# A change to a kernel

A Trainium2 kernel in raw Bass. Each change is traced through the code before it is run; then its result is given, and at the end why.

## The inputs

From the reference program:

~~~python
D_MODEL = 1024
BATCH = 1
SEQ = 256
DEPTH = 2
DEC_BATCH = 8
DEC_SEQ = 1
PAST_LEN = 2048
PAGE_SIZE = 128
N_EVEN = (DEPTH + 1) // 2
N_ODD = DEPTH // 2
ALPHA = (2 * DEPTH) ** 0.25
BETA = (8 * DEPTH) ** -0.25
LN_EPS = 1e-5
MIX_WIDTH = D_MODEL
A_HEADS = 4
A_DK = 128
A_DV = 128
A_WIDTH = A_HEADS * A_DV
A_CHUNK = 64
B_WIDTH = MIX_WIDTH - A_WIDTH
POOL_SIZES = (2, 4, 8, 16)
B_GROUPS = len(POOL_SIZES)
B_GW = B_WIDTH // B_GROUPS
POOL_CTX = max(POOL_SIZES) - 1
IN_A_WIDTH = 2 * A_HEADS * A_DK + 2 * A_WIDTH + B_WIDTH
C_HEADS = 16
C_KV_HEADS = 2
C_GROUP = C_HEADS // C_KV_HEADS
C_HD = 64
WINDOW = 128
C_SCALE = C_HD ** -0.5
IN_C_WIDTH = (C_HEADS + 2 * C_KV_HEADS) * C_HD
N_MEM = 256
M_HEADS = 4
M_HD = D_MODEL // M_HEADS
M_SCALE = M_HD ** -0.5
PEER_HEADS = 8
N_KEYS = 128
N_EXPERTS = N_KEYS * N_KEYS
PEER_DQ = 256
PEER_TOPK = 16
PEER_BLOCK = 128
kernel_name = 'hybrid_hgrn2_pool_swa_peer_step'
F32 = jnp.float32
~~~

The reference program's inputs, by name, type and shape:

~~~text
x_prompt: float32 [1, 256, 1024]
x_sample: float32 [8, 1, 1024]
mem_prompt: float32 [1, 256, 1024]
state_hgrn: float32 [1, 8, 4, 128, 128]
state_pool: float32 [1, 8, 15, 512]
cache_swa_k: float32 [1, 8, 128, 2, 64]
cache_swa_v: float32 [1, 8, 128, 2, 64]
cache_mem_k: float32 [2, 8, 256, 4, 256]
cache_mem_v: float32 [2, 8, 256, 4, 256]
w_in_a: float32 [1, 1024, 2560]
hgrn_gamma: float32 [2, 512]
hgrn_norm_g: float32 [1, 512]
pool_w: float32 [1, 4, 128, 128]
pool_scale: float32 [1, 512]
w_out_a: float32 [1, 1024, 1024]
w_in_c: float32 [1, 1024, 1280]
attn_sinks: float32 [1, 16]
w_out_c: float32 [1, 1024, 1024]
mem_wq: float32 [2, 1024, 1024]
mem_wkv: float32 [2, 1024, 2048]
mem_wo: float32 [2, 1024, 1024]
peer_wq: float32 [2, 1024, 2048]
peer_subkeys: float32 [2, 8, 2, 128, 128]
peer_u: float32 [2, 16384, 1024]
peer_v: float32 [2, 16384, 1024]
ln_g: float32 [2, 3, 1024]
ln_b: float32 [2, 3, 1024]
~~~

## The kernel

This version passes the check below. Parts that the changes do not touch are left out, as marked.

~~~python
from contextlib import ExitStack
import concourse.bass as bass
from concourse import mybir
F32 = mybir.dt.float32
F32R = mybir.dt.float32r
F16 = mybir.dt.float16
U32 = mybir.dt.uint32
ALU = mybir.AluOpType
ACT = mybir.ActivationFunctionType
AX = mybir.AxisListType.X
P = 128
D = 1024
DC = D // P
TP = 256
TS = 8
T = TP + TS
TX = T + 2
LAYERS = 2
ALPHA = float((2 * LAYERS) ** 0.25)
# ... lines 20 to 22 left out
CHUNK = 64
LEVELS = tuple(1 << i for i in range(6))
POOL_SIZES = (2, 4, 8, 16)
CTX = 15
KV = 2
# ... lines 28 to 30 left out
MHD = 256
NMEM = 256
PH = 8
TOPK = 16
NKEYS = 128
LOWEST = -3.0e38
SLOTS = 4
# ... lines 38 to 46 left out
        step = Step(nc, io, top)
# ... lines 48 to 61 left out
class Step:
    def __init__(self, nc, io, top):
        self.nc, self.io = nc, io
        self.sb = lambda name, shape, dt=F32, ctx=top: ctx.enter_context(nc.sbuf_tensor(name, shape, dt))
        self.ring, self.ring_lo = self.pair("slab_ring", [P, SLOTS, D], "slab_ring_lo", [P, SLOTS, DC, P])
# ... lines 67 to 69 left out
        self.operand_at = (nc.sbuf_base + 31) // 32 * 32
        self.own, operand_hi = self.pair("sample_own_rows", [P, DC * T], "operand_hi", [P, DC, T])
        self.mixed, operand_lo = self.pair("mixed_T", [P, DC, T], "operand_lo", [P, DC, T])
# ... lines 73 to 78 stand in the diff
        self.product_done = nc.alloc_semaphore("projection_product_done")
        self.slab_hi_ready = nc.alloc_semaphore("projection_slab_hi_ready")
        self.slab_lo_ready = [nc.alloc_semaphore(f"projection_slab_lo{g}_ready") for g in range(2)]
        self.half_product_done = nc.alloc_semaphore("projection_half_product_done")
        self.split_number = {}
        self.mixed_split = (None, None)
        self.u_split = nc.alloc_semaphore("u_half_slab_split")
        self.u_product = nc.alloc_semaphore("u_half_product_done")
        self.v_split = nc.alloc_semaphore("v_half_slab_split")
        self.stored = nc.alloc_semaphore("outputs_stored")
        self.constants_ready = nc.alloc_semaphore("constants_ready")
        self.vector_done = nc.alloc_semaphore("vector_instruction_done")
        self.scalar_done = nc.alloc_semaphore("scalar_instruction_done")
        self.gpsimd_done = nc.alloc_semaphore("gpsimd_instruction_done")
# ... lines 93 to 95 left out
        self.hidden = nc.dram_tensor("decoded_hidden", (P, NKEYS * TS), F32, kind="Internal").ap()
        self.slabs = []
        kinds = {"projection": 0, "u": 0, "v": 0}
        for layer in range(LAYERS):
# ... lines 100 to 106 left out
        self.used = 0
        self.loaded = 0
    def pair(self, name, shape, name_r, shape_r, ctx=None):
        address = (self.nc.sbuf_base + 31) // 32 * 32
        one = self.sb(name, shape, ctx=ctx) if ctx else self.sb(name, shape)
        return one, self.nc.alloc_sbuf_tensor_at(name_r, shape_r, F32R, offset=address)
# ... lines 113 to 124 left out
    def sem(self, name):
        s = self.nc.alloc_semaphore(name)
        self.layer_sems.append(s)
        return s
    def link(self, engine, name, instruction, wait=True):
        sem = {"vector": self.vector_done, "scalar": self.scalar_done, "gpsimd": self.gpsimd_done}[name]
        self.count[name] += 1
        instruction.then_inc(sem, 1)
        if wait:
            engine.wait_ge(sem, self.count[name])
# ... lines 135 to 137 left out
    def slot_free(self, sp, n):
        if n < SLOTS:
            return
# ... lines 141 to 148 stand in the diff
            self.slot_free(sp, n)
            sp.dma_start(self.ring[:, n % SLOTS, :], src[k]).then_inc(self.slab_ready[n % SLOTS], 16)
        self.loaded = max(self.loaded, min(end, len(self.slabs)))
    def wait_slab(self, engine, n):
        engine.wait_ge(self.slab_ready[n % SLOTS], 16 * (n // SLOTS + 1))
    def slab(self, n):
        return self.ring[:, n % SLOTS, :].rearrange("p (c m) -> p c m", c=DC)
    def product_count(self, n):
        assert self.slabs[n][0] == "projection"
        return self.slabs[n][1] + 1
    def open_attention(self, layer, ctx):
        self.attention_at = (self.nc.sbuf_base + 31) // 32 * 32
        self.q = self.sb(f"query_T{layer}", [P, DC, T], ctx=ctx)
        self.mem_k = self.sb(f"mem_k_T{layer}", [P, DC, NMEM], ctx=ctx)
        self.mem_v = self.sb(f"mem_v{layer}", [P, NMEM // P, D], ctx=ctx)
    def open_caches(self, layer, ctx):
        self.cache = [self.sb(f"cache_k_T{layer}", [P, TS, DC, NMEM], ctx=ctx),
                      self.sb(f"cache_v{layer}", [P, TS, NMEM // P, D], ctx=ctx)]
# ... lines 167 to 172 left out
    def load_values(self, sp, layer, b, part):
        sp.dma_start(self.cache[1][:, b], self.io["cache_v"][layer, b]).then_inc(self.values_loaded[part], 16)
    def store_result(self):
        nc, io = self.nc, self.io
# ... lines 177 to 194 left out
def split_low(step, engine, n, halves):
    nc, k = step.nc, step.split_number[n]
    for g in halves:
        cs = slice(g * HC, (g + 1) * HC)
        engine.wait_ge(step.slab_hi_ready, 2 * k + g + 1)
        (nc.gpsimd if engine is nc.gpsimd else nc.vector).tensor_tensor(
            step.ring_lo[:, n % SLOTS, cs], step.slab(n)[:, cs], step.slab_hi[:, (k + 1) % 2, cs].bitcast(F32),
            ALU.subtract).then_inc(step.slab_lo_ready[g], 1)
def slabs_split(step, pool, n, halves=(0,)):
    for g in halves:
        pool.wait_ge(step.slab_lo_ready[g], step.split_number[n] + 1)
def product(step, pe, n, bank, s_part=None, operand=None, width=T, between=None, s_from=0, s_ahead=None):
    nc, k = step.nc, step.split_number[n]
    xh, xl = operand or step.operand
    wh, wl = step.slab_hi[:, (k + 1) % 2], step.ring_lo[:, n % SLOTS]
# ... lines 210 to 219 left out
        last = nc.tensor.matmul(out, wl[:, c, :], xh[:, c, :], start=False, stop=(c == DC - 1))
# ... lines 221 to 227 left out
class Fold:
    def __init__(self, step, layer, which, count, room, split=0, chunks=0, operand=None, first_bank=3, mixed=(None, None)):
        self.operand, self.first_bank = operand or step.operand, first_bank
        self.mixed_written, self.ahead_split = mixed
        self.step, self.layer, self.which, self.count, self.split, self.chunks = step, layer, which, count, split, chunks
        self.base = step.used
# ... lines 234 to 237 left out
        part = lambda n, k: room[:, n * T:(n + k) * T]
# ... lines 239 to 266 left out
        step, nc = self.step, self.step.nc
# ... lines 268 to 292 left out
    def scalar(self, act, result, scale, after, before_last=None):
        step, nc = self.step, self.step.nc
        hi = step.operand[0]
        if not self.split:
            split_high(step, act, self.base)
        for c in range(self.chunks, DC):
            if self.mixed_written is not None:
                act.wait_ge(self.mixed_written, 2 * c + 2)
            nc.scalar.activation(hi[:, c, :], step.mixed[:, c, :], ACT.Copy).then_inc(self.mixed_hi, 1)
# ... lines 302 to 305 left out
        for j in range(DC):
            split_high(step, act, self.base + j + 2)
            act.wait_ge(self.res, j + 1)
            nc.scalar.activation(step.later[:, 0, j, 0:T], step.x[:, j, :], ACT.Identity,
                                 scale=self.g(j)).then_inc(self.scaled_hi, 1)
# ... lines 311 to 313 left out
        def columns(k):
            act.wait_ge(step.product_done, step.product_count(self.query + k))
            nc.scalar.activation(self.columns[:, k, :], step.ps[:, self.bank(k), T:TX], ACT.Copy,
                                 scale=scale).then_inc(self.cols, 1)
# ... lines 318 to 349 left out
    def vector(self, dve, result, scale, after, ready=None):
        step, nc = self.step, self.step.nc
        hi, lo = step.operand
# ... lines 353 to 412 left out
    def gpsimd(self, pool):
        step, nc = self.step, self.step.nc
        x = step.x
        for j in range(DC + self.count):
            if j >= self.split:
                split_low(step, pool, self.base + j, (0,))
            c = j - 2
            if 1 <= c < DC - 1:
                pool.wait_ge(self.res, c + 1)
                if c >= 2:
                    pool.wait_ge(self.added, c - 1)
                nc.gpsimd.tensor_tensor(self.total, self.total if c >= 2 else x[:, 0, :], x[:, c, :],
                                        ALU.add).then_inc(self.added, 1)
        slabs_split(step, pool, self.query + self.count - 1)
# ... lines 427 to 429 left out
def attention_to_peer_query(step, layer, block):
    nc, io, ps = step.nc, step.io, step.ps
    L = f"_{layer}"
# ... lines 433 to 435 left out
    first = Fold(step, layer, 0, DC, cv[:].rearrange("p b m d -> p (b m d)"), 2, CHUNKS_AHEAD if layer % 2 else 0,
# ... lines 437 to 439 left out
    step.big = at("expert_activations", [P, NKEYS, T], 0)
# ... lines 441 to 445 left out
    hi = at("cross_operand_hi", [P, DC, T], keys_at, F32R)
    lo = step.operand[1]
# ... lines 448 to 452 left out
    scale = MHD ** -0.5
    nothing = lambda n: None
# ... lines 455 to 459 left out
    with ExitStack() as c1:
        room = step.squares[:].rearrange("p c t -> p (c t)")[:, 0:2 * D]
        two = (step.split_number[second.base] + 1) % 2
# ... lines 463 to 531 left out
        s_hi = step.sem("u_hi_ready" + L)
# ... lines 533 to 753 left out
        self.step, self.base, self.mem, self.bank_of = step, base, mem, bank
# ... lines 755 to 774 left out
        step, nc = self.step, self.step.nc
# ... lines 776 to 783 left out
        step, nc = self.step, self.step.nc
# ... lines 785 to 788 left out
def hgrn_pool_mixer(step, layer):
    nc, io, ps = step.nc, step.io, step.ps
    H4 = HEADS_A
    NP, NS = H4 * TP, H4 * TS
    base = step.used
    with ExitStack() as ctx:
# ... lines 795 to 821 left out
        NB = 3
# ... lines 823 to 839 left out
        def difference(dve, i):
            if i >= NB:
                dve.wait_ge(s_pd, 2 + i - NB + 1)
            half = LEVELS[i]
# ... lines 844 to 867 left out
        with ExitStack() as c1, nc.Block("mixer_in", no_gpsimd_drain=True) as block:
# ... lines 869 to 872 left out
            s_cp = step.sem("chunk_copied")
# ... lines 874 to 919 left out
            def _(pe):
                def first_product():
                    wh, wl = step.slab_hi[:, 1], step.ring_lo[:, base % SLOTS]
# ... lines 923 to 1064 left out
        base = step.used
        with ExitStack() as c1, nc.Block("mixer_attention", no_gpsimd_drain=True) as block:
# ... lines 1067 to 1340 left out
            def _(dve):
# ... lines 1342 to 1386 left out
                first = tiles(kd)[:, :, 0, :]
# ... lines 1388 to 1428 left out
CHUNKS_AHEAD = 6
def window_mixer(step, layer, block):
    nc, io, ps = step.nc, step.io, step.ps
    base = step.used
    with ExitStack() as ctx:
# ... lines 1434 to 1447 left out
        PAIRS = TS * KV
# ... lines 1449 to 1453 left out
        with ExitStack():
            s_cp = step.sem("window_chunk_copied")
# ... lines 1456 to 1501 left out
        base = step.used
        with ExitStack() as c1:
# ... lines 1504 to 1533 left out
            s_xc = step.sem("window_mixed_chunk_hi_ready")
# ... lines 1535 to 1781 left out
def peer(step, layer, block, query):
    nc, io, ps = step.nc, step.io, step.ps
    L = f"_{layer}"
    with ExitStack() as ctx:
        step.sb("room_of_expert_activations" + L, [P, NKEYS, T], ctx=ctx)
        big = step.big
# ... lines 1788 to 1799 left out
        over, step.layer_sems = step.layer_sems, []
# ... lines 1801 to 1812 left out
def peer_up(step, layer, block, big, qT, scratch, query_part, row_index, row_gate, ahead):
    nc, io, ps = step.nc, step.io, step.ps
    L = f"_{layer}"
    base = step.used
    ub = step.slabs[base][1]
    query, keys_ready, s_xl, s_hi, first_hi = query_part
# ... lines 1819 to 1829 left out
    NB = 3
    GBANKS = 5
    iota = ps[:, 7, 0:P]
    with ExitStack() as c1:
        step.sb("room_of_u_hi" + L, [P, 4, HC, P], ctx=c1)
        hi, first_v_lo = ahead[2:4]
# ... lines 1836 to 1863 left out
        s_wh = step.sem("first_w_hi_ready" + L)
        wh, wl = ahead[0:2]
# ... lines 1866 to 1880 left out
        def _(pool):
            def split(i, s, first=False):
                for g in range(2):
                    pool.wait_ge(s_hi, 2 * (SLOTS * i + s) + g + 1)
                    buf = (2 * s + g) % 4
                    part = first_hi if first and s < 2 else hi
# ... lines 1887 to 1896 left out
        def _(pe):
# ... lines 1898 to 1918 left out
            def up(i, s, first):
# ... lines 1920 to 1924 left out
                part = first_hi if first and s < 2 else hi
                bank = ps[:, s % 2, 0:T]
                for g in range(2):
                    pe.wait_ge(step.u_split, 2 * (ub + SLOTS * i + s) + g + 1)
                    buf = (2 * s + g) % 4
# ... lines 1930 to 1977 left out
        def _(act):
            def high(i, s, g):
                if g == 0:
                    act.wait_ge(step.slab_ready[s], ready(i))
                act.wait_ge(step.u_product, half_done(SLOTS * i + s - 2, g))
                buf = (2 * s + g) % 4
                nc.scalar.activation(hi[:, buf], step.slab(s)[:, g * HC:(g + 1) * HC, :], ACT.Copy).then_inc(s_hi, 1)
# ... lines 1985 to 2024 left out
            for n in range(PLAIN, NKEYS):
# ... lines 2026 to 2037 left out
                if n == NKEYS - 2:
                    act.wait_ge(s_ga, GROUPS)
                    nc.scalar.activation(wh[:], big[:, 0, 0:TP], ACT.Copy).then_inc(s_wh, 1)
                    step.wait_slab(act, base + NKEYS)
                    for g in range(2):
                        nc.scalar.activation(hi[:, g], step.slab(v_slot)[:, chunks_of(g), :], ACT.Copy).then_inc(s_vh, 1)
        @block.vector
        def _(dve):
            link = lambda ins, wait=True: step.link(dve, "vector", ins, wait)
            rest = take(2 * PH * P).rearrange("p (k n) -> p k n", n=P)
# ... lines 2048 to 2053 left out
            part = take(PH * TOPK, U32).rearrange("p (h n) -> p h n", h=PH)
            partf = take(PH * TOPK).rearrange("p (h n) -> p h n", h=PH)
            cand2 = rest.rearrange("p k n -> p (k n)").rearrange("p (h n) -> p h n", h=PH)
            def route(t, heads, score, chosen):
# ... lines 2058 to 2107 left out
                nc.vector.tensor_copy(partf[:, 0, 0:1], part[:, 0, 0:1]).then_inc(s_rt, 1)
# ... lines 2109 to 2117 left out
            for t, (w, heads) in enumerate(((pick[:, 0, 2, :], PH), (pick[:, 1, 2, :], PH), (pick_s[:, 2, :], 1))):
# ... lines 2119 to 2123 left out
                nc.vector.tensor_tensor(w, w, d.unsqueeze(2).to_broadcast([P, heads, TOPK]), ALU.mult).then_inc(s_w, 1)
# ... lines 2125 to 2174 left out
            for n in range(PLAIN, NKEYS):
                gated = GROUP * groups_before(n)
                if gated:
                    dve.wait_ge(s_g, n + 1)
                    nc.vector.tensor_tensor(big[:, n, 0:gated], gelu_part[:, (n - FIRST_GATED) % 2, 0:gated],
                                            big[:, n, 0:gated], ALU.mult).then_inc(s_wm, 1)
# ... lines 2181 to 2186 left out
                if n == NKEYS - 2:
                    dve.wait_ge(s_wh, 1)
                    nc.vector.tensor_tensor(wl[:], big[:, 0, 0:TP], wh[:].bitcast(F32), ALU.subtract)
                    for g in range(2):
                        dve.wait_ge(s_vh, g + 1)
                        nc.vector.tensor_tensor(first_v_lo[:, chunks_of(g), :], step.slab(v_slot)[:, chunks_of(g), :],
                                                hi[:, g].bitcast(F32), ALU.subtract).then_inc(step.v_split, 1)
    step.used += NKEYS
# ... lines 2195 to 2206 stand in the diff
    room = step.squares[:].rearrange("p c t -> p (c t)")
    dense = room[:, 0:NKEYS * TS]
    own = room[:, 1536:1536 + NG * 32].rearrange("p (j n) -> p j n", n=32)
# ... lines 2210 to 2213 left out
                       room[:, 2062 + 20 * t:2063 + 20 * t], room[:, 2063 + 20 * t:2064 + 20 * t])
    flat = big[:].rearrange("p n t -> p (n t)")
    z = [flat[:, 0:D], flat[:, D:2 * D], flat[0:TS, 2 * D:3 * D]]
# ... lines 2217 to 2223 stand in the diff
        w_at = (nc.sbuf_base + 31) // 32 * 32
        wh = step.sb("w_hi" + L, [P, 2, TP], F32R, ctx=c1)
        wl = step.sb("w_lo" + L, [P, 2, TP], F32R, ctx=c1)
        v_at = step.operand_at + (w_at - step.operand_at) % SAME_PLACE
# ... lines 2228 to 2234 stand in the diff
        s_dense = step.sem("decoded_hidden_copied" + L)
        s_out = step.sem("decoded_hidden_stored" + L)
        s_hid = step.sem("decoded_hidden_gathered" + L)
# ... lines 2238 to 2244 left out
        s_ys = step.sem("decoded_output_ready" + L)
        s_xt = step.sem("x_tokens_transposed" + L)
        s_xc = step.sem("x_tokens_copied" + L)
        s_std = step.sem("decoded_deviation_ready" + L)
        s_var = step.sem("decoded_variance_ready" + L)
        def token_round(r):
            t, g = r // 2, r % 2
            a, b = TOKEN_TILES[t]
# ... lines 2253 to 2270 stand in the diff
        @block.gpsimd
        def _(pool):
            pool.wait_ge(step.v_split, 2 * vb + 2)
# ... lines 2274 to 2280 left out
            pool.wait_ge(step.u_product, 2 * (step.slabs[base - 1][1] + 1))
            fetch(1)
            fetch(3)
            pool.wait_ge(s_y, 2)
# ... lines 2285 to 2288 left out
                nc.gpsimd.indirect_dma_start(hidden[:, j:j + 1], None, hidden_of,
                                             bass.IndirectOffsetOnAxis(row_index[:, 1, j:j + 1], 0)).then_inc(s_hid, 16)
            pool.wait_ge(s_val, 1)
# ... lines 2292 to 2312 stand in the diff
                    nc.scalar.activation(dense.rearrange("p (n t) -> p n t", t=TS), big[:, :, TP:T],
                                         ACT.Copy).then_inc(s_dense, 1)
                if n == SUM_FROM:
                    act.wait_ge(s_val, NG // NB)
                    for g in range(2):
                        nc.scalar.activation(got[:, 0, g * HALF:(g + 1) * HALF], ps[:, 6 + g, :], ACT.Copy).then_inc(s_part, 1)
                for r in range(6):
                    if n == TOKENS_AT[r] + 1:
# ... lines 2321 to 2350 stand in the diff
                                         axis=AX).then_inc(s_tab, 1)
                if n == OWN_AT:
                    dve.wait_ge(s_hid, 16 * NG)
# ... lines 2354 to 2357 left out
                    nc.vector.tensor_tensor(own[:, :, 0:TS], hidden.unsqueeze(2).to_broadcast([P, NG, TS]),
                                            token_of.unsqueeze(1).to_broadcast([P, NG, TS]), ALU.mult).then_inc(s_own, 1)
                if n == SUM_FROM + 5:
                    dve.wait_ge(s_xc, 6)
                    dve.wait_ge(s_ys, 1)
                    link = lambda ins: step.link(dve, "vector", ins)
# ... lines 2364 to 2392 stand in the diff
                        v_hi, v_lo, w_hi, w_lo = first_hi[:, half], first_lo[:, half], ahead[0][:], ahead[1][:]
                    else:
                        v_hi, v_lo, w_hi, w_lo = hi[:, buf, :], lo[:, buf, :], wh[:, b, :], wl[:, b, :]
                    for t in range(2):
# ... lines 2397 to 2404 stand in the diff
                    for q in range(NB):
                        if g == 0:
                            pe.wait_ge(s_got[q], 16 * (m + 1))
                        last = nc.tensor.matmul(ps[32 * q:32 * q + 32, 6 + g, :], own[:, NB * m + q, :],
                                                got[:, q, g * HALF:(g + 1) * HALF], start=(m == 0), stop=(m == NG // NB - 1))
                last.then_inc(s_val, 1)
            def add_groups():
                pe.wait_ge(s_part, 2)
                for g in range(2):
                    last = nc.tensor.matmul(ps[0:TS, (4, 6)[g], :], group_of, got[:, 0, g * HALF:(g + 1) * HALF],
                                            start=True, stop=True)
                last.then_inc(s_ys, 1)
            def token_transposes(r):
                t, g, a, b = token_round(r)
                if r:
                    pe.wait_ge(s_xc, r)
# ... lines 2421 to 2448 stand in the diff
                        last = nc.tensor.matmul(bank, wh[:, b, ts], lo[:, buf, :], start=False, stop=(n == NKEYS - 1))
                        if n == NKEYS - 1:
                            last.then_inc(norm.tile_done, 1)
            norm.tensor(pe)
    step.used += NKEYS
KEEP_BUSY = 14
TOKEN_TILES = ((0, P), (P, TP), (TP, T))
class TokenNorm:
    FIRST_BANK = 4
    def __init__(self, step, layer, z, small, next_slab):
        self.step, self.layer, self.z, self.small, self.next_slab = step, layer, z, small, next_slab
        self.sub = layer * 3 + 2
        HALF = D // 2
        self.halves = [slice(g * HALF, (g + 1) * HALF) for g in range(2)]
        L = f"_{layer}"
# ... lines 2464 to 2467 left out
        self.sums = step.sem("residual_half_ready" + L)
# ... lines 2469 to 2487 left out
        step = self.step
# ... lines 2489 to 2493 left out
    def vector(self, dve):
        step, nc, z = self.step, self.step.nc, self.z
        xh, xl = step.operand
        link = lambda ins: step.link(dve, "vector", ins)
        def residual(t):
# ... lines 2499 to 2506 stand in the diff
                dve.wait_ge(self.sums, 2 * t + g + 1)
                last = nc.vector.bn_stats(stats[:, 6 * g:6 * g + 6], z[t][:, self.halves[g]])
# ... lines 2509 to 2522 left out
        nc.vector.tensor_scalar(z[1][:, self.halves[0]], z[1][:, self.halves[0]], mv[:, 0:1], std, ALU.subtract,
                                ALU.mult).then_inc(self.normed_v, 1)
        def low(c):
            dve.wait_ge(self.hi_a, c + 1)
            nc.vector.tensor_tensor(xl[:, 2 * c + 1, :], step.x[:, 2 * c + 1, :], xh[:, 2 * c + 1, :].bitcast(F32),
                                    ALU.subtract).then_inc(self.lo_v, 1)
        for c in range(DC // 2):
            j = 2 * c + 1
            dve.wait_ge(self.turned, j + 1)
            nc.vector.tensor_scalar(step.x[:, j, :], self.bank(j), self.g(j), self.b(j), ALU.mult, ALU.add).then_inc(self.xv, 1)
# ... lines 2533 to 2539 left out
    def tensor(self, pe):
        step, nc, z = self.step, self.step.nc, self.z
# ... lines 2542 to 2556 left out
        pe.wait_ge(self.sums, 4)
# ... lines 2558 to 2569 left out
        wh, wl = step.slab_hi[:, (k + 1) % 2], step.ring_lo[:, n % SLOTS]
# ... lines 2571 to 2582 left out
    def scalar(self, act):
        step, nc, z = self.step, self.step.nc, self.z
# ... lines 2585 to 2589 left out
        def normed(t, halves):
            stats, mv, std, shift = self.small(t)
            act.wait_ge(self.shift, t + 1)
            for g in halves:
                half = z[t][:, self.halves[g]]
                nc.scalar.activation(half, half, ACT.Identity, scale=std, bias=shift).then_inc(self.normed_a, 1)
# ... lines 2596 to 2603 left out
        for c in range(DC // 2):
            j = 2 * c
            act.wait_ge(self.turned, j + 1)
            nc.scalar.activation(step.x[:, j, :], self.bank(j), ACT.Identity, scale=self.g(j), bias=self.b(j)).then_inc(self.xa, 1)
# ... lines 2608 to 2620 stand in the diff
                                    ALU.subtract).then_inc(self.lo_p, 1)
        pool.wait_ge(self.lo_p, DC // 2)
_PROJ_COUNTS = (20 + 16 + 8 + 8 + 8 + 16, 12 + 16 + 8 + 8 + 8 + 16)
_OUTS = {
# ... lines 2625 to 2629 left out
    "mem_k_out": (LAYERS, P, DC, NMEM), "mem_v_out": (LAYERS, P, NMEM // P, D),
# ... lines 2631 to 2653 left out
def kernel(**inputs):
# ... lines 2655 to 2660 left out
    def slabs(w):
# ... lines 2662 to 2677 left out
    part = [w[:, i * 512:(i + 1) * 512] for i in (0, 1, 3, 2, 4)]
    first = (part, [wc[:, :nq]] + dup)
    outs = (a["w_out_a"][0], a["w_out_c"][0])
    cols = []
    for layer in range(LAYERS):
# ... lines 2683 to 2700 left out
    io = {k: nc.dram_tensor(f"in_{k}", v.shape, F32, kind="ExternalInput").ap() for k, v in arrays.items()}
    for k, shape in _OUTS.items():
        io[k] = nc.dram_tensor(f"out_{k}", shape, F32, kind="ExternalOutput").ap()
# ... lines 2704 to 2721 left out
~~~

## The check

Each version is built for the chip and then run in the instruction-level simulator with its race detector on. The run must end, and the outputs must be finite and agree with the reference within bounds. A version can fail by a data race, a semaphore race, a deadlock, NaN or inf, wrong values, a read of memory that it has not written, or a refusal by the build. The simulator fills memory that was never written with NaN and refuses most reads of bytes that still belong to an earlier tile.

## Change 1, to the kernel above

~~~diff
--- before.py
+++ after.py
@@ -73,6 +73,7 @@
         self.operand = (operand_hi, operand_lo)
         self.operand_end = nc.sbuf_base
         self.later = None
+        self.squares_at = (nc.sbuf_base + 31) // 32 * 32
         self.squares, self.slab_hi = self.pair("squares", [P, DC, T], "slab_hi", [P, 2, DC, P])
         self.ps = top.enter_context(nc.psum_tensor("banks", [P, 8, 512], F32))
         self.slab_ready = [nc.alloc_semaphore(f"slab_ready{s}") for s in range(SLOTS)]
@@ -141,8 +142,10 @@
         kind, k = self.slabs[n - SLOTS][:2]
         if kind == "projection":
             sp.wait_ge(self.product_done, k + 1)
+        elif kind == "u":
+            sp.wait_ge(self.u_product, 2 * (k + 1))
         else:
-            sp.wait_ge(self.u_product if kind == "u" else self.v_split, 2 * (k + 1))
+            sp.wait_ge(self.v_split, 2 * (k // NKEYS * SINGLES + single(k % NKEYS) + 1))
     def load_until(self, sp, end):
         for n in range(self.loaded, min(end, len(self.slabs))):
             _, _, src, k = self.slabs[n]
@@ -2195,12 +2198,30 @@
     return s_g, s_wm
 FIRST_GATED = next(n for n in range(NKEYS) if groups_before(n))
 SAME_PLACE = 512
-OWN_AT, VALUES_AT, SUM_FROM, UNROLLED = 10, (12, 18), 22, 32
+OWN_AT, VALUES_AT, SUM_FROM = 10, (12, 18), 22
+DECODED_STD_AT, DECODED_NORM_AT = 30, 31
+PAIRS_FROM, PAIRS_END = 32, 124
+PAIRS = (PAIRS_END - PAIRS_FROM) // SLOTS
+SINGLES = NKEYS - 2 * PAIRS
+def in_pair(n):
+    return PAIRS_FROM <= n < PAIRS_END and n % SLOTS < 2
+def single(n):
+    assert not in_pair(n)
+    if n < PAIRS_FROM:
+        return n
+    if n >= PAIRS_END:
+        return n - 2 * PAIRS
+    return n - 2 * ((n - PAIRS_FROM) // SLOTS + 1)
+ACT_OF = {"a11": 0, "a12": 1, "a22": 2, "s3": 3, "s1": 4, "s2": 5, "s4": 6}
+VAL_OF = {"t1": 0, "t3": 1, "t2": 2, "t4": 3, "b11": 4, "b21": 5, "b22": 6}
+PAIR_PRODUCTS = (("a11", "b11", 4), ("a12", "b21", 0), ("s4", "b22", 1), ("s1", "t1", 5), ("s3", "t3", 7), ("s2", "t2", 6),
+                 ("a22", "t4", 2))
+PER_PAIR = len(PAIR_PRODUCTS)
 def peer_down(step, layer, block, big, row_index, row_gate, ahead, s_read, s_gated, over):
     nc, io, ps = step.nc, step.io, step.ps
     L = f"_{layer}"
     base = step.used
-    vb = step.slabs[base][1]
+    vb = layer * SINGLES
     HALF = D // 2
     NG = TOPK // 2
     NB = 4
@@ -2217,7 +2238,9 @@
     FREED = -(-3 * D // T)
     TOKENS_AT = (13, 16, 19, 21, 23, 25)
     norm = TokenNorm(step, layer, z, small, base + NKEYS if layer + 1 < LAYERS else None)
+    big_at = step.attention_at
     with ExitStack() as c1:
+        got_at = (nc.sbuf_base + 31) // 32 * 32
         got = step.sb("gathered_rows" + L, [P, NB, D], ctx=c1)
         first_hi = ahead[2][:, 0:2].rearrange("p b c m -> p (b c m)")
         first_lo = ahead[3][:].rearrange("p c m -> p (c m)")
@@ -2228,7 +2251,31 @@
         assert v_at + 2 * 4 * HALF * 4 <= step.operand_end
         hi, lo = (nc.alloc_sbuf_tensor_at(f"v_{name}" + L, [P, 4, HALF], F32R, offset=v_at + k * 4 * HALF * 4)
                   for k, name in enumerate(("hi", "lo")))
+        parts_at = step.squares_at
+        wp = nc.alloc_sbuf_tensor_at("pair_w_parts" + L, [P, 2, PER_PAIR, P], F32R, offset=parts_at)
+        ws = nc.alloc_sbuf_tensor_at("pair_w_sums" + L, [P, PER_PAIR, P], F32, offset=parts_at + PER_PAIR * P * 4)
+        low_at = got_at + (parts_at - got_at) % SAME_PLACE
+        assert low_at + PER_PAIR * HALF * 4 <= got_at + NB * D * 4
+        pair_lo = nc.alloc_sbuf_tensor_at("pair_v_lo" + L, [P, PER_PAIR, HALF], F32R, offset=low_at)
+        pair_sum = nc.alloc_sbuf_tensor_at("pair_v_sums" + L, [P, PER_PAIR, HALF], F32, offset=low_at)
+        high_at = big_at + 3 * D * 4
+        high_at += (parts_at - high_at) % SAME_PLACE
+        pair_hi = nc.alloc_sbuf_tensor_at("pair_v_hi" + L, [P, PER_PAIR, HALF], F32R, offset=high_at)
+        PASSED = -(-(high_at + PER_PAIR * HALF * 4 - big_at) // (4 * T))
         s_hi = step.sem("v_hi_ready" + L)
+        s_t13 = nc.alloc_semaphore("pair_value_sums_of_two_ready" + L)
+        s_t24 = nc.alloc_semaphore("pair_value_sums_of_more_ready" + L)
+        s_ws = nc.alloc_semaphore("pair_w_sums_ready" + L)
+        s_s2 = nc.alloc_semaphore("pair_w_sum_of_three_ready" + L)
+        s_pvh = nc.alloc_semaphore("pair_v_hi_ready" + L)
+        s_pvl = nc.alloc_semaphore("pair_v_lo_ready" + L)
+        s_pwh = nc.alloc_semaphore("pair_w_hi_ready" + L)
+        s_pwl = nc.alloc_semaphore("pair_w_lo_ready" + L)
+        s_q = nc.alloc_semaphore("pair_product_ready" + L)
+        s_q1c = nc.alloc_semaphore("pair_first_sum_copied" + L)
+        s_cv = nc.alloc_semaphore("pair_sums_added_vector" + L)
+        s_cp = nc.alloc_semaphore("pair_sums_added_gpsimd" + L)
+        pair_sems = [s_t13, s_t24, s_ws, s_s2, s_pvh, s_pvl, s_pwh, s_pwl, s_q, s_q1c, s_cv, s_cp]
         s_wh = step.sem("w_hi_ready" + L)
         s_wl = step.sem("w_lo_ready" + L)
         s_y = step.sem("down_half_product_ready" + L)
@@ -2253,18 +2300,21 @@
             return t, g, a, b
         @block.sync
         def _(sp):
-            def refill(i, s):
-                sp.wait_ge(step.v_split, 2 * (vb + SLOTS * i + s + 1 - SLOTS))
-                sp.dma_start(step.ring[:, s, :], io["v"][layer * P + SLOTS * i + s]).then_inc(step.slab_ready[s], 16)
-            for s in range(2):
-                refill(1, s)
+            def refill(n):
+                before = n - SLOTS
+                if in_pair(before):
+                    pair = (before - PAIRS_FROM) // SLOTS
+                    sp.wait_ge(s_pvl, 4 * pair + 2)
+                    sp.wait_ge(s_t24, 2 * pair + 1 + before % 2)
+                else:
+                    sp.wait_ge(step.v_split, 2 * (vb + single(before) + 1))
+                sp.dma_start(step.ring[:, n % SLOTS, :], io["v"][layer * P + n]).then_inc(step.slab_ready[n % SLOTS], 16)
+            for n in range(SLOTS, SLOTS + 2):
+                refill(n)
             sp.wait_ge(s_dense, 1)
             sp.dma_start(step.hidden, dense).then_inc(s_out, 16)
-            for s in range(2, SLOTS):
-                refill(1, s)
-            with sp.Fori(2, NKEYS // SLOTS) as i:
-                for s in range(SLOTS):
-                    refill(i, s)
+            for n in range(SLOTS + 2, NKEYS):
+                refill(n)
             step.loaded = base + NKEYS
             step.load_until(sp, base + NKEYS + SLOTS)
             norm.sync(sp)
@@ -2292,21 +2342,76 @@
             nc.clear_and_free_semaphores(over)
             for j in range(NB, NG):
                 fetch(j)
-            norm.gpsimd(pool)
+            def sums_of_more(pair):
+                pool.wait_ge(s_t13, pair + 1)
+                if pair:
+                    pool.wait_ge(s_q, PER_PAIR * (pair - 1) + 6)
+                nc.gpsimd.tensor_tensor(pair_sum[:, 2, :], pair_sum[:, 1, :], step.ring[:, 0, 0:HALF], ALU.add).then_inc(s_t24, 1)
+                pool.wait_ge(s_t24, 2 * pair + 1)
+                if pair:
+                    pool.wait_ge(s_q, PER_PAIR * pair)
+                nc.gpsimd.tensor_tensor(pair_sum[:, 3, :], pair_sum[:, 2, :], step.ring[:, 1, 0:HALF], ALU.add).then_inc(s_t24, 1)
+            def low(n):
+                k = single(n)
+                for g in range(2):
+                    pool.wait_ge(s_hi, 2 * k + g - 1)
+                    buf = (2 * k + g) % 4
+                    nc.gpsimd.tensor_tensor(lo[:, buf, :], step.ring[:, n % SLOTS, g * HALF:(g + 1) * HALF],
+                                            hi[:, buf, :].bitcast(F32), ALU.subtract).then_inc(step.v_split, 1)
+            pool.wait_ge(s_ys, 1)
+            for pair in range(PAIRS):
+                sums_of_more(pair)
+                if pair == 0:
+                    pool.wait_ge(step.v_split, 2 * (vb + single(PAIRS_FROM - 1) + 1))
+                for s in range(2, SLOTS):
+                    low(PAIRS_FROM + SLOTS * pair + s)
+            pool.wait_ge(s_cv, 2)
+            nc.gpsimd.tensor_tensor(z[1][:, 0:HALF], z[1][:, 0:HALF], pair_sum[:, 0, :], ALU.subtract).then_inc(s_cp, 1)
+            pool.wait_ge(s_cv, 3)
+            for t in range(2):
+                nc.gpsimd.tensor_tensor(z[t][:, HALF:D], z[t][:, HALF:D], pair_sum[:, 1, :], ALU.add).then_inc(s_cp, 1)
+            pool.wait_ge(s_cp, 3)
+            norm.gpsimd(pool, pair_sems)
         @block.scalar
         def _(act):
-            def high(i, s, first):
-                n = SLOTS * i + s
-                act.wait_ge(step.slab_ready[s], 16 * (base // SLOTS + 1) + 16 * i)
+            def high(n):
+                s, k = n % SLOTS, single(n)
+                step.wait_slab(act, base + n)
                 for g in range(2):
-                    if not (first and s < 2):
-                        act.wait_ge(s_y, 2 * n + g - 3)
+                    if k >= 2:
+                        act.wait_ge(s_y, 2 * k + g - 3)
                     if g:
-                        nc.scalar.activation(wh[:, s % 2, :], big[:, n, 0:TP], ACT.Copy).then_inc(s_wh, 1)
-                    nc.scalar.activation(hi[:, (2 * s + g) % 4, :], step.ring[:, s, g * HALF:(g + 1) * HALF],
+                        nc.scalar.activation(wh[:, k % 2, :], big[:, n, 0:TP], ACT.Copy).then_inc(s_wh, 1)
+                    nc.scalar.activation(hi[:, (2 * k + g) % 4, :], step.ring[:, s, g * HALF:(g + 1) * HALF],
                                          ACT.Copy).then_inc(s_hi, 1)
-            for n in range(1, UNROLLED):
-                high(n // SLOTS, n % SLOTS, n < SLOTS)
+            def used(pair, k):
+                if pair:
+                    act.wait_ge(s_q, PER_PAIR * (pair - 1) + k)
+            def pair_high(pair):
+                n = PAIRS_FROM + SLOTS * pair
+                step.wait_slab(act, base + n)
+                used(pair, 1)
+                nc.scalar.activation(pair_hi[:, 4, :], step.ring[:, 0, 0:HALF], ACT.Copy).then_inc(s_pvh, 1)
+                step.wait_slab(act, base + n + 1)
+                used(pair, 3)
+                nc.scalar.activation(pair_hi[:, 5:7, :].rearrange("p b f -> p (b f)"), step.ring[:, 1, :],
+                                     ACT.Copy).then_inc(s_pvh, 1)
+                nc.scalar.activation(wp[:, 0, 0, :], big[:, n, 0:P], ACT.Copy).then_inc(s_pwh, 1)
+                used(pair, PER_PAIR)
+                nc.scalar.activation(wp[:, 0, 1:3, :].rearrange("p b f -> p (b f)"), big[:, n + 1, 0:TP],
+                                     ACT.Copy).then_inc(s_pwh, 1)
+                act.wait_ge(s_t13, pair + 1)
+                nc.scalar.activation(pair_hi[:, 0:2, :].rearrange("p b f -> p (b f)"),
+                                     pair_sum[:, 0:2, :].rearrange("p b f -> p (b f)"), ACT.Copy).then_inc(s_pvh, 1)
+                act.wait_ge(s_ws, pair + 1)
+                nc.scalar.activation(wp[:, 0, 3:PER_PAIR, :].rearrange("p b f -> p (b f)"),
+                                     ws[:, 3:PER_PAIR, :].rearrange("p b f -> p (b f)"), ACT.Copy).then_inc(s_pwh, 1)
+            def pair_high_last(pair):
+                act.wait_ge(s_t24, 2 * pair + 2)
+                nc.scalar.activation(pair_hi[:, 2:4, :].rearrange("p b f -> p (b f)"),
+                                     pair_sum[:, 2:4, :].rearrange("p b f -> p (b f)"), ACT.Copy).then_inc(s_pvh, 1)
+            for n in range(1, PAIRS_FROM):
+                high(n)
                 if n == 1:
                     act.wait_ge(s_gated, NKEYS - FIRST_GATED)
                     act.wait_ge(s_read, NKEYS)
@@ -2321,30 +2426,81 @@
                         t, g, a, b = token_round(r)
                         act.wait_ge(s_xt, r + 1)
                         act.wait_ge(s_wl, FREED - 1)
-                        nc.scalar.activation(z[t][:, g * HALF:(g + 1) * HALF], ps[0:b - a, 5, :], ACT.Copy).then_inc(s_xc, 1)
-                if n == UNROLLED - 2:
+                        nc.scalar.activation(z[t][:, g * HALF:(g + 1) * HALF], ps[0:b - a, 5, :], ACT.Copy,
+                                             scale=ALPHA).then_inc(s_xc, 1)
+                if n == DECODED_STD_AT:
                     act.wait_ge(s_var, 1)
                     stats, mv, std, shift = small(2)
                     nc.scalar.activation(std[0:TS], mv[0:TS, 1:2], ACT.Sqrt, bias=step.eps[0:TS]).then_inc(s_std, 1)
-            with act.Fori(UNROLLED // SLOTS, NKEYS // SLOTS) as i:
-                for s in range(SLOTS):
-                    high(i, s, False)
+            act.wait_ge(s_ys, 1)
+            act.wait_ge(s_wl, PASSED)
+            for pair in range(PAIRS):
+                n = PAIRS_FROM + SLOTS * pair
+                pair_high(pair)
+                high(n + 2)
+                pair_high_last(pair)
+                high(n + 3)
+            act.wait_ge(s_q, PER_PAIR * PAIRS)
+            nc.scalar.activation(pair_sum[:, 2, :], ps[:, 4, :], ACT.Copy).then_inc(s_q1c, 1)
+            for n in range(PAIRS_END, NKEYS):
+                high(n)
             norm.scalar(act)
         @block.vector
         def _(dve):
-            def low(i, s):
-                n = SLOTS * i + s
+            def w_low(n):
+                k = single(n)
+                dve.wait_ge(s_wh, k)
+                nc.vector.tensor_tensor(wl[:, k % 2, :], big[:, n, 0:TP], wh[:, k % 2, :].bitcast(F32),
+                                        ALU.subtract).then_inc(s_wl, 1)
+            def low(n):
+                k = single(n)
                 for g in range(2):
                     if g:
-                        dve.wait_ge(s_wh, n)
-                        nc.vector.tensor_tensor(wl[:, s % 2, :], big[:, n, 0:TP], wh[:, s % 2, :].bitcast(F32),
-                                                ALU.subtract).then_inc(s_wl, 1)
-                    dve.wait_ge(s_hi, 2 * n + g - 1)
-                    buf = (2 * s + g) % 4
-                    nc.vector.tensor_tensor(lo[:, buf, :], step.ring[:, s, g * HALF:(g + 1) * HALF],
+                        w_low(n)
+                    dve.wait_ge(s_hi, 2 * k + g - 1)
+                    buf = (2 * k + g) % 4
+                    nc.vector.tensor_tensor(lo[:, buf, :], step.ring[:, n % SLOTS, g * HALF:(g + 1) * HALF],
                                             hi[:, buf, :].bitcast(F32), ALU.subtract).then_inc(step.v_split, 1)
-            for n in range(1, UNROLLED):
-                low(n // SLOTS, n % SLOTS)
+            def used(pair, k):
+                if pair:
+                    dve.wait_ge(s_q, PER_PAIR * (pair - 1) + k)
+            def pair_v_low(pair, k, blocks, source):
+                dve.wait_ge(s_pvh, 4 * pair + k + 1)
+                flat_of = lambda part: part[:, blocks, :].rearrange("p b f -> p (b f)")
+                nc.vector.tensor_tensor(flat_of(pair_lo), source, flat_of(pair_hi).bitcast(F32), ALU.subtract).then_inc(s_pvl, 1)
+            def pair_w_low(pair, k, blocks, source):
+                dve.wait_ge(s_pwh, 3 * pair + k + 1)
+                flat_of = lambda part: part[:, blocks, :].rearrange("p b f -> p (b f)")
+                nc.vector.tensor_tensor(flat_of(wp[:, 1]), source, flat_of(wp[:, 0]).bitcast(F32), ALU.subtract).then_inc(s_pwl, 1)
+            def pair_low(pair):
+                n = PAIRS_FROM + SLOTS * pair
+                two = slice(0, 2)
+                sums = lambda blocks: pair_sum[:, blocks, :].rearrange("p b f -> p (b f)")
+                pair_v_low(pair, 0, slice(4, 5), step.ring[:, 0, 0:HALF])
+                step.wait_slab(dve, base + n + 1)
+                used(pair, 5)
+                halves = step.ring[:, 0:2, :].rearrange("p s (g f) -> p (s g) f", g=2)
+                nc.vector.tensor_tensor(pair_sum[:, two, :], halves[:, 0:4:3, :],
+                                        halves[:, 1:2, :].to_broadcast([P, 2, HALF]), ALU.add).then_inc(s_t13, 1)
+                pair_v_low(pair, 1, slice(5, 7), step.ring[:, 1, :])
+                used(pair, 6)
+                a11, a21, a12, a22 = (big[:, n + s, t * P:(t + 1) * P] for s in range(2) for t in range(2))
+                nc.vector.tensor_tensor(ws[:, 3, :], a11, a21, ALU.subtract)
+                nc.vector.tensor_tensor(ws[:, 4, :], a22, a21, ALU.subtract).then_inc(s_s2, 1)
+                dve.wait_ge(s_s2, 2 * pair + 1)
+                nc.vector.tensor_tensor(ws[:, 5, :], a11, ws[:, 4, :], ALU.add).then_inc(s_s2, 1)
+                dve.wait_ge(s_s2, 2 * pair + 2)
+                nc.vector.tensor_tensor(ws[:, 6, :], a12, ws[:, 5, :], ALU.subtract).then_inc(s_ws, 1)
+                pair_w_low(pair, 0, slice(0, 1), big[:, n, 0:P])
+                pair_w_low(pair, 1, slice(1, 3), big[:, n + 1, 0:TP])
+                dve.wait_ge(s_t24, 2 * pair + 1)
+                pair_v_low(pair, 2, slice(0, 2), sums(slice(0, 2)))
+                pair_w_low(pair, 2, slice(3, PER_PAIR), ws[:, 3:PER_PAIR, :].rearrange("p b f -> p (b f)"))
+                w_low(n + 2)
+                pair_v_low(pair, 3, slice(2, 4), sums(slice(2, 4)))
+                w_low(n + 3)
+            for n in range(1, PAIRS_FROM):
+                low(n)
                 if n == 1:
                     nc.vector.reduce_sum(token_of, step.ident.rearrange("p (b t) -> p t b", t=TS), axis=AX)
                     nc.vector.reduce_sum(group_of, step.ident.rearrange("p (b t) -> p t b", t=32)[:, 0:TS, :],
@@ -2364,29 +2520,45 @@
                     stats, mv, std, shift = (part[0:TS] for part in small(2))
                     for g in range(2):
                         half = z[2][:, g * HALF:(g + 1) * HALF]
-                        link(nc.vector.scalar_tensor_tensor(out=half, in0=half, scalar=ALPHA, in1=ps[0:TS, (4, 6)[g], :],
-                                                            op0=ALU.mult, op1=ALU.add))
+                        link(nc.vector.tensor_tensor(half, half, ps[0:TS, (4, 6)[g], :], ALU.add))
                         last = nc.vector.bn_stats(stats[:, 6 * g:6 * g + 6], half)
                     link(last)
                     nc.vector.bn_aggr(mv, stats).then_inc(s_var, 1)
-                if n == UNROLLED - 1:
+                if n == DECODED_NORM_AT:
                     dve.wait_ge(s_std, 1)
                     link(nc.vector.reciprocal(std, std))
                     nc.vector.tensor_scalar(z[2], z[2], mv[:, 0:1], std, ALU.subtract, ALU.mult).then_inc(norm.decoded, 1)
-            with dve.Fori(UNROLLED // SLOTS, NKEYS // SLOTS) as i:
-                for s in range(SLOTS):
-                    low(i, s)
+            for pair in range(PAIRS):
+                pair_low(pair)
+            q1, q5, q6, q7 = (ps[:, k, :] for k in range(4, 8))
+            spread, rest = pair_sum[:, 0, :], pair_sum[:, 1, :]
+            add = lambda out, a, b, op, sem: nc.vector.tensor_tensor(out, a, b, op).then_inc(sem, 1)
+            dve.wait_ge(s_q1c, 1)
+            add(z[0][:, 0:HALF], z[0][:, 0:HALF], q1, ALU.add, s_cv)
+            add(spread, q6, pair_sum[:, 2, :], ALU.subtract, s_cv)
+            dve.wait_ge(s_cv, 2)
+            add(rest, spread, q5, ALU.subtract, s_cv)
+            dve.wait_ge(step.v_split, 2 * (vb + single(PAIRS_END - 1) + 1))
+            low(PAIRS_END)
+            dve.wait_ge(s_cp, 1)
+            add(z[1][:, 0:HALF], z[1][:, 0:HALF], q7, ALU.add, s_cv)
+            low(PAIRS_END + 1)
+            dve.wait_ge(s_cp, 3)
+            add(z[1][:, HALF:D], z[1][:, HALF:D], q7, ALU.subtract, s_cv)
+            for n in range(PAIRS_END + 2, NKEYS):
+                low(n)
+            dve.wait_ge(s_cv, 5)
             norm.vector(dve)
         @block.tensor
         def _(pe):
-            def down(i, s, first, final):
-                n = SLOTS * i + s
-                b = s % 2
+            def down(n):
+                k, first = single(n), n == 0
+                b = k % 2
                 if not first:
-                    pe.wait_ge(s_wl, n)
+                    pe.wait_ge(s_wl, k)
                 for g in range(2):
-                    pe.wait_ge(step.v_split, 2 * (vb + n) + g + 1)
-                    buf = (2 * s + g) % 4
+                    pe.wait_ge(step.v_split, 2 * (vb + k) + g + 1)
+                    buf = (2 * k + g) % 4
                     if first:
                         pe.wait_ge(s_read, NKEYS - 1 + g)
                         half = slice(g * HALF, (g + 1) * HALF)
@@ -2397,8 +2569,19 @@
                         bank, ts = ps[:, 2 * t + g, :], slice(t * P, (t + 1) * P)
                         nc.tensor.matmul(bank, w_hi[:, ts], v_hi, start=first, stop=False)
                         nc.tensor.matmul(bank, w_lo[:, ts], v_hi, start=False, stop=False)
-                        last = nc.tensor.matmul(bank, w_hi[:, ts], v_lo, start=False, stop=final)
+                        last = nc.tensor.matmul(bank, w_hi[:, ts], v_lo, start=False, stop=False)
                     last.then_inc(s_y, 1)
+            def down_pair(pair):
+                w_parts_of = {"a11": 1, "a12": 2, "a22": 2, "s1": 3, "s2": 3, "s3": 3, "s4": 3}
+                v_parts_of = {"b11": 1, "b21": 2, "b22": 2, "t1": 3, "t3": 3, "t2": 4, "t4": 4}
+                for w, v, k in PAIR_PRODUCTS:
+                    pe.wait_ge(s_pwl, 3 * pair + w_parts_of[w])
+                    pe.wait_ge(s_pvl, 4 * pair + v_parts_of[v])
+                    bank, a, b = ps[:, k, :], ACT_OF[w], VAL_OF[v]
+                    nc.tensor.matmul(bank, wp[:, 0, a, :], pair_hi[:, b, :], start=(k >= 4 and pair == 0), stop=False)
+                    nc.tensor.matmul(bank, wp[:, 1, a, :], pair_hi[:, b, :], start=False, stop=False)
+                    nc.tensor.matmul(bank, wp[:, 0, a, :], pair_lo[:, b, :], start=False,
+                                     stop=(k >= 4 and pair == PAIRS - 1)).then_inc(s_q, 1)
             def values(m):
                 pe.wait_ge(s_own, 1)
                 for g in range(2):
@@ -2421,28 +2604,31 @@
                 for k in range(HC):
                     last = nc.tensor.transpose(ps[0:b - a, 5, k * P:(k + 1) * P], step.x[:, g * HC + k, a:b], step.ident)
                 last.then_inc(s_xt, 1)
-            for n in range(UNROLLED):
-                down(n // SLOTS, n % SLOTS, n == 0, False)
+            for n in range(PAIRS_FROM):
+                down(n)
                 if n in VALUES_AT:
                     values(VALUES_AT.index(n))
                 if n == SUM_FROM + 1:
                     add_groups()
                 if n in TOKENS_AT:
                     token_transposes(TOKENS_AT.index(n))
-            with pe.Fori(UNROLLED // SLOTS, NKEYS // SLOTS - 1) as i:
-                for s in range(SLOTS):
-                    down(i, s, False, False)
-            for s in range(SLOTS - 2):
-                down(NKEYS // SLOTS - 1, s, False, False)
+            pe.wait_ge(s_var, 1)
+            for pair in range(PAIRS):
+                down_pair(pair)
+                for s in range(2, SLOTS):
+                    down(PAIRS_FROM + SLOTS * pair + s)
+            for n in range(PAIRS_END, NKEYS - 2):
+                down(n)
             for t in range(2):
                 for n in (NKEYS - 2, NKEYS - 1):
-                    b = n % 2
+                    k = single(n)
+                    b = k % 2
                     if t == 0:
-                        pe.wait_ge(s_wl, n)
+                        pe.wait_ge(s_wl, k)
                     for g in range(2):
                         if t == 0:
-                            pe.wait_ge(step.v_split, 2 * (vb + n) + g + 1)
-                        buf = (2 * n + g) % 4
+                            pe.wait_ge(step.v_split, 2 * (vb + k) + g + 1)
+                        buf = (2 * k + g) % 4
                         bank, ts = ps[:, 2 * t + g, :], slice(t * P, (t + 1) * P)
                         nc.tensor.matmul(bank, wh[:, b, ts], hi[:, buf, :], start=False, stop=False)
                         nc.tensor.matmul(bank, wl[:, b, ts], hi[:, buf, :], start=False, stop=False)
@@ -2499,8 +2685,7 @@
             for g in range(2):
                 dve.wait_ge(self.tile_done, 2 * t + g + 1)
                 half = z[t][:, self.halves[g]]
-                nc.vector.scalar_tensor_tensor(out=half, in0=half, scalar=ALPHA, in1=step.ps[:, 2 * t + g, :], op0=ALU.mult,
-                                               op1=ALU.add).then_inc(self.sums, 1)
+                nc.vector.tensor_tensor(half, half, step.ps[:, 2 * t + g, :], ALU.add).then_inc(self.sums, 1)
         def moments(t):
             stats, mv, std, shift = self.small(t)
             for g in range(2):
@@ -2608,13 +2793,15 @@
             if self.next_slab is not None:
                 act.wait_ge(self.xv, c + 1)
                 nc.scalar.activation(xh[:, j + 1, :], step.x[:, j + 1, :], ACT.Copy).then_inc(self.hi_a, 1)
-    def gpsimd(self, pool):
+    def gpsimd(self, pool, passed):
         step, nc = self.step, self.step.nc
         xh, xl = step.operand
         if self.next_slab is None:
             return
         split_low(step, pool, self.next_slab, (0, 1))
         split_low(step, pool, self.next_slab + 1, (0, 1))
+        pool.wait_ge(self.sums, 1)
+        nc.clear_and_free_semaphores(passed)
         for c in range(DC // 2):
             pool.wait_ge(self.hi_v, c + 1)
             nc.gpsimd.tensor_tensor(xl[:, 2 * c, :], step.x[:, 2 * c, :], xh[:, 2 * c, :].bitcast(F32),
~~~

### Trace

1. Hunks in order.
 - `squares_at` records the address of `squares`/`slab_hi`.
 - `slot_free` changes the v threshold to count singles.
 - Constants and maps give 23 pairs over n=32..123, `SINGLES`=82.
 - `peer_down` adds `wp`/`ws` over `squares`, `pair_lo`/`pair_sum` over `got`, `pair_hi` over `big`, and 12 semaphores.
 - SP `refill` is unrolled.
 - Pool gains `sums_of_more`, `low` and the final z sums.
 - Act gains `pair_high`, `pair_high_last`, and `scale=ALPHA` on the z copies.
 - DVE gains `pair_low` and the combination of banks 4..7.
 - PE gains `down_pair` on banks 0,1,2,4..7.
 - `TokenNorm` drops ALPHA and clears `pair_sems`.

2. Algebra. `halves[:, 0:4:3]` is b11,b22, and block 1 is b12. So t1=b11+b12, t3=b22+b12, t2=t3+b11, t4=t2+b21. Weights: s3=a11-a21, s1=a22-a21, s2=a11+s1, s4=a12-s2.
 - C11 = bank0 (a12·b21) + q1.
 - `spread`=q6-q1 and `rest`=spread-q5 = a11(b12+b22)+(a22-a21)b22. Adding s4·b22 in bank 1 leaves a11·b12+a12·b22, the wanted C12.
 - C21: bank2 a22·t4 - spread + q7 = a21·b11+a22·b21.
 - C22: rest-q7 = a21·b12+a22·b22.
 
 All four agree with the signs in the final adds.

3. ALPHA. z now takes `scale=ALPHA` in the PSUM copy, and both `scalar_tensor_tensor` sites become plain adds, z[2] included. Each residual is scaled exactly once.

4. Counters. single(31)=31, single(34)=32, single(35)=33, single(38)=34, single(123)=123-46=77, single(124)=78, single(127)=81. `s_hi` after high(k,g) is 2k+g-1, which is what both `low` functions await. Act's `s_y >= 2k+g-3` equals completion of down(k-2,g), freeing `hi`/`lo` buffer (2k+g)%4. For g=1 it is 2k-2, freeing `wh[k%2]`; `wl` follows through `s_wh >= k`. For layer 1, vb=82, and `slot_free` gives 2·(82+single+1), consistent. It is asked only for v slabs 124..127, so the assert holds.

5. Do two engines increment `v_split` unordered? DVE does up to n=31. Pool waits 2(vb+32) before its first `low`. DVE waits 2(vb+78) before `low(PAIRS_END)`. The increments are handed over in order.

6. Storage of `wp`/`ws`. `wp` is 2·7·512=7168 B; `ws` starts 3584 in, exactly over `wp[:,1]`. The low is formed in place: `ws[3:7]` becomes `wp[1,3:7]`. Could DVE overwrite weights that PE still reads? `used(pair, 6)` covers products 3..6, all s-operands. a22 is product 7, and its low waits on `s_pwh` 3p+2, which Act posts after `used(pair, PER_PAIR)`. In `room`, `wp` ends at float 1792, where `own` ends. `dense`, `own` and the gathered hidden values were consumed before `s_ys`, which Act, Pool and DVE all await. `small`, from 2048 on, is clear.

7. `pair_sum`/`pair_lo` over `got`. 14336 B plus at most 511 fits 16384 B. All gathers and `add_groups` precede `s_ys`. t13 for pair p waits product 5 of p-1, the last reader of blocks 0,1. Pool's block 2 waits product 6, block 3 product 7. In-place lowering of block 1 must follow Pool's read: `dve.wait_ge(s_t24, 2 * pair + 1)` closes it. Lowering of 2:4 waits `s_pvh` 4p+4, which follows `s_t24` 2p+2.

8. `pair_hi` over `big`. It begins at or after byte 12288, beyond the three z tiles, and ends below 12288+511+14336=27135, so row 25 is the last touched; PASSED is 26. `s_wl >= 26` means rows through 26 were read; pairs read rows 32 on. That `big` begins at `attention_at` rests on an omitted helper; the printed `at(..., 0)` agrees. Act rewrites: block 4 after product 1, 5:7 after product 3, the rest after 7.

9. Ring refills. For n=36: before=32, `s_pvl >= 2`, `s_t24 >= 1`; for n=37 `s_t24 >= 2`. Readers of slot 0 are Act, DVE low, DVE t13 and Pool's t2. Pool waited `s_t13`, so `s_t24` covers t13; `s_pvl` covers DVE lows and hence Act's high. Slots 2,3 use `v_split`, single(34)+1=33. Refill 124,125 uses pair 22: `s_pvl >= 90`.

10. Deadlock, pair 0. Act posts b11; DVE lows it, waits slab 33, posts t13; Act posts b21/b22 and weights, awaits t13 and then `s_ws`, both posted by DVE needing only earlier Act posts. Pool's t24 needs t13 only. Act high(34) needs `s_y` of k=30, which PE has passed. `pair_high_last` needs t24=2; DVE `w_low(34)` follows high(34); then 2:4, then `w_low(35)` follows high(35). Middle pair p: Act needs `s_q` 7p, and PE can finish pair p-1 with nothing from pair p. Act high(n+3) needs down(k-2), the previous pair's single. Pool's lows of pair p-1 precede its sums of p. SP requests slab n+2 after n,n+1, whose waits concern pair p-1. No cycle appears, and the last pair is the same.

11. PSUM. Banks 4,6 were last read by DVE before `s_var`, which PE awaits. Bank 5's Act reads are covered by `s_xc` 6 ahead of that on DVE, and banks 6,7 by `s_part`. `start` on banks 4..7 occurs only at pair 0; banks 0..3 never restart, so accumulation continues. At the end Act reads bank 4 at `s_q` 161; DVE waits `s_q1c` before reading it, while PE then writes only banks 0..3. Could `norm.tensor` reuse banks 4+ early in its omitted lines? PE first waits `v_split` for n=127, a DVE instruction behind every q read. The Trainium skill's PSUM page says Act/Vector queues are strict FIFO, so a later completion stands behind those reads. Each new DVE instruction has at most one PSUM tensor; Pool touches only SBUF.

12. Final sums. `s_cv`: z0=1, spread=2, rest=3, z1 first half=4, z1 second half=5. Pool subtracts spread after 2 and adds rest after 3; DVE's q7 adds wait `s_cp` 1 and 3. No z half is updated by two engines together, and `s_cv >= 5` precedes `norm.vector`. The Act copy into `pair_sum[2]` follows product 161, so PE no longer reads `pair_lo[2]`.

13. The clear. Pool waits `sums >= 1`, which follows DVE's whole tail and PE's `tile_done`, hence the last `high(127)` and SP's pair refills. Every final increment was awaited: `s_s2` 46, `s_pwl` 69, `s_pvl` 92, `s_t24` 46. The clear is ordered. In the last layer it is skipped, with no later user. The total against the 256 semaphores on the core, of which some are reserved, cannot be formed from the printed lines.

14. Operand forms. ws[3] has no increment of its own, but `s_ws` comes from a later DVE instruction. ws[5] and ws[6] wait on `s_s2` before reading the prior result, as the Trainium skill's VectorE page demands for a same-engine read after write. The strided and broadcast views stay within the free dimension.

15. Weighing. No fault is found. The riskiest new access is the in-place lowering of `pair_sum[1]` while Pool derives t2 from it, closed by `dve.wait_ge(s_t24, 2 * pair + 1)`. What remains uncertain is the semaphore budget and the omitted `at` helper and norm lines. The forecast is a pass.

Verdict before the run: it passes the check (chance of passing: 80 in 100).

### Result

The version passed the check. It also gave the right result on a Trainium2 chip.

## Why change 1 passed

A near version failed with a data race:

~~~text
PsumBankConflict: PSUM bank conflict (core 0): Activation READ(banks) and the earlier DVE READ(banks) both use PSUM bank 4, partitions 0-31, and nothing orders them: the earlier instruction is DVE instruction #1806 and engine Activation is only synchronized with DVE instructions through #1804.
Prior Instruction I-13253 : DVE TensorTensor wait:S[pair_product_ready_0]>=161 out=[dt.float32@expert_activations_0_2279_set:[[33792, 128], [1, 512]]] in=[dt.float32@expert_activations_0_2279_set:[[33792, 128], [1, 512]], dt.float32@banks_set+2048:[[4096, 128], [1, 512]]] op=AluOpType.add  update:S[pair_sums_added_vector_0]++1
[cut]
~~~

From that version to this one:

~~~diff
--- before.py
+++ after.py
@@ -2372,7 +2372,5 @@
                 nc.gpsimd.tensor_tensor(z[t][:, HALF:D], z[t][:, HALF:D], pair_sum[:, 1, :], ALU.add).then_inc(s_cp, 1)
             pool.wait_ge(s_cp, 3)
-            pool.wait_ge(s_cv, 5)
-            nc.clear_and_free_semaphores(pair_sems)
-            norm.gpsimd(pool)
+            norm.gpsimd(pool, pair_sems)
         @block.scalar
         def _(act):
@@ -2536,7 +2534,6 @@
             spread, rest = pair_sum[:, 0, :], pair_sum[:, 1, :]
             add = lambda out, a, b, op, sem: nc.vector.tensor_tensor(out, a, b, op).then_inc(sem, 1)
-            dve.wait_ge(s_q, PER_PAIR * PAIRS)
+            dve.wait_ge(s_q1c, 1)
             add(z[0][:, 0:HALF], z[0][:, 0:HALF], q1, ALU.add, s_cv)
-            dve.wait_ge(s_q1c, 1)
             add(spread, q6, pair_sum[:, 2, :], ALU.subtract, s_cv)
             dve.wait_ge(s_cv, 2)
@@ -2797,5 +2794,5 @@
                 act.wait_ge(self.xv, c + 1)
                 nc.scalar.activation(xh[:, j + 1, :], step.x[:, j + 1, :], ACT.Copy).then_inc(self.hi_a, 1)
-    def gpsimd(self, pool):
+    def gpsimd(self, pool, passed):
         step, nc = self.step, self.step.nc
         xh, xl = step.operand
@@ -2804,4 +2801,6 @@
         split_low(step, pool, self.next_slab, (0, 1))
         split_low(step, pool, self.next_slab + 1, (0, 1))
+        pool.wait_ge(self.sums, 1)
+        nc.clear_and_free_semaphores(passed)
         for c in range(DC // 2):
             pool.wait_ge(self.hi_v, c + 1)
~~~

The easiest place to break was PSUM bank 4 (`q1`) after the last pair. Two engines read it: Activation, by `nc.scalar.activation(pair_sum[:, 2, :], ps[:, 4, :], ACT.Copy).then_inc(s_q1c, 1)`, and DVE, in the first `add` into `z[0][:, 0:HALF]`. In the near version both waited only for product 23·7 = 161. DVE used `dve.wait_ge(s_q, PER_PAIR * PAIRS)` and waited for `s_q1c` only before the second `add`. The message names exactly this pair: I-13253, a DVE add waiting for 161, against an Activation read of bank 4. Neither read waited for the other.

This version puts `dve.wait_ge(s_q1c, 1)` before the first `add`. Activation waits for 161 before its copy, so this single wait orders the reads and also implies that all products are complete, which covers `q5`, `q6` and `q7`.

The message supplies the rule applied. The Trainium skill's PSUM page supports it for the chip: accesses by two engines to one bank and quadrant collide, and ScalarE and VectorE reads together raised the error on 20 of 20 executes.

The near diff also moves the clear of `pair_sems`. The cut message shows nothing about that move.

The trace in hindsight. The forecast was right. Step 11 holds the deciding fact: Activation reads bank 4 at 161 and "DVE waits `s_q1c` before reading it". Step 15 ranked the in-place lowering of `pair_sum[1]` as riskiest. Its guard `dve.wait_ge(s_t24, 2 * pair + 1)` is real, but no run shows a version without it (not run). The recount agrees: 23 pairs, 82 singles, 161 products, 46 for `s_s2` and `s_t24`, 92 for `s_pvl`, 69 for `s_pwl`, and PASSED 26. The pass settles for the simulator the semaphore budget left open in step 13. It also settles that the omitted `at` helper (step 8) and norm lines (step 11) did no harm.

To carry over. When a change lets two engines read one PSUM bank after the same product count, check that one read waits for the other's completion, because on trn2 two reads of one bank and quadrant also collide.
